# A change to a kernel

A Trainium2 kernel in Tile for eight cores. Each change is traced through the code before it is run; then its result is given, and at the end why.

## The reference

~~~python
import jax, jax.numpy as jnp
from jax import lax
import numpy as np
D_MODEL = 1024
BATCH = 1
SEQ = 1024
DEPTH = 1
CHUNK = 64
GMLP_BLOCK = 128
GMLP_WIDTH = D_MODEL
GMLP_GROUPS = 8
GMLP_GROUP_DIM = GMLP_WIDTH // GMLP_GROUPS
CONV_WIDTH = D_MODEL
CONV_K = 3
PEER_HEADS = 8
PEER_KEY_DIM = 256
PEER_HALF = PEER_KEY_DIM // 2
PEER_N_KEYS = 128
PEER_N_EXPERTS = PEER_N_KEYS * PEER_N_KEYS
PEER_TOPK = 16
PEER_TOKEN_BLOCK = 128
IN_COLS = 2 * GMLP_WIDTH + 3 * CONV_WIDTH + 2 * D_MODEL
DEEPNORM_ALPHA = (2.0 * DEPTH) ** 0.25
DEEPNORM_BETA = (8.0 * DEPTH) ** -0.25
LN_EPS = 1e-5
kernel_name = "hybrid_gmlp_shortconv_peer_deepnorm_adaln"
def _layer_norm(x, g=None, b=None):
    xf = x.astype(jnp.float32)
    mu = jnp.mean(xf, axis=-1, keepdims=True)
    var = jnp.mean(jnp.square(xf - mu), axis=-1, keepdims=True)
    y = (xf - mu) * lax.rsqrt(var + LN_EPS)
    if g is not None:
        y = y * g.astype(jnp.float32) + b.astype(jnp.float32)
    return y.astype(x.dtype)
def _adaln(x, shift, scale):
    return _layer_norm(x) * (1 + scale[:, None, :]) + shift[:, None, :]
def _gmlp_mixer(u, v, ln_g, ln_b, w_s, b_s):
    bsz, seq, _ = v.shape
    u = jax.nn.gelu(u)
    v = _layer_norm(jax.nn.gelu(v), ln_g, ln_b)
    pos = jnp.arange(GMLP_BLOCK)
    mask = (pos[None, :] // CHUNK) <= (pos[:, None] // CHUNK)
    w = jnp.where(mask[None], w_s, 0)
    vb = v.reshape(bsz, seq // GMLP_BLOCK, GMLP_BLOCK, GMLP_GROUPS, GMLP_GROUP_DIM)
    mixed = jnp.einsum('gij,bnjgc->bnigc', w, vb) + b_s.T[None, None, :, :, None]
    return u * mixed.reshape(bsz, seq, GMLP_WIDTH)
def _short_conv_mixer(g_b, g_c, z, conv_w):
    seq = z.shape[1]
    zc = jnp.pad(g_c * z, ((0, 0), (CONV_K - 1, 0), (0, 0)))
    y = sum(zc[:, k:k + seq] * conv_w[k] for k in range(CONV_K))
    return g_b * y
def _peer(h, w_q, sub_keys, expert_u, expert_v):
    bsz, seq, d = h.shape
    xt = h.reshape((bsz * seq) // PEER_TOKEN_BLOCK, PEER_TOKEN_BLOCK, d)
    def block(xb):
        t = xb.shape[0]
        q = (xb @ w_q).reshape(t, PEER_HEADS, 2, PEER_HALF)
        s = jnp.einsum('thpd,hpkd->thpk', q, sub_keys).astype(jnp.float32)
        s1, i1 = lax.top_k(s[:, :, 0], PEER_TOPK)
        s2, i2 = lax.top_k(s[:, :, 1], PEER_TOPK)
        cand_s = (s1[..., :, None] + s2[..., None, :]).reshape(t, PEER_HEADS, PEER_TOPK * PEER_TOPK)
        cand_i = (i1[..., :, None] * PEER_N_KEYS + i2[..., None, :]).reshape(t, PEER_HEADS, PEER_TOPK * PEER_TOPK)
        top_s, sel = lax.top_k(cand_s, PEER_TOPK)
        idx = jnp.take_along_axis(cand_i, sel, axis=-1)
        gate = jax.nn.softmax(top_s, axis=-1).astype(xb.dtype)
        u = jnp.take(expert_u, idx, axis=0)
        act = jax.nn.gelu(jnp.einsum('thkd,td->thk', u, xb))
        v = jnp.take(expert_v, idx, axis=0)
        return jnp.einsum('thk,thkd->td', gate * act, v)
    return lax.map(block, xt).reshape(bsz, seq, d)
def setup_float32(seed: int = 0) -> dict:
    key = jax.random.key(0)
    ks = jax.random.split(key, 24)
    nrm = lambda k, shape, s: jax.random.normal(k, shape, jnp.float32) * s
    L, D = DEPTH, D_MODEL
    gate_bias = jnp.concatenate([jnp.zeros((2 * D,)), jnp.ones((D,))] * 2)
    return {
        "x": nrm(ks[0], (BATCH, SEQ, D), 1.0),
        "c": nrm(ks[1], (BATCH, D), 1.0),
        "w_cond": nrm(ks[2], (L, D, 6 * D), 0.5 * D ** -0.5),
        "b_cond": gate_bias[None] + nrm(ks[3], (L, 6 * D), 0.02),
        "w_in": nrm(ks[4], (L, D, IN_COLS), D ** -0.5),
        "gmlp_ln_g": 1.0 + nrm(ks[5], (L, GMLP_WIDTH), 0.05),
        "gmlp_ln_b": nrm(ks[6], (L, GMLP_WIDTH), 0.02),
        "w_spatial": nrm(ks[7], (L, GMLP_GROUPS, GMLP_BLOCK, GMLP_BLOCK), GMLP_BLOCK ** -0.5),
        "b_spatial": 1.0 + nrm(ks[8], (L, GMLP_GROUPS, GMLP_BLOCK), 0.1),
        "conv_w": nrm(ks[9], (L, CONV_K, CONV_WIDTH), CONV_K ** -0.5),
        "p_a": nrm(ks[10], (L, GMLP_WIDTH, D), DEEPNORM_BETA * GMLP_WIDTH ** -0.5),
        "p_b": nrm(ks[11], (L, CONV_WIDTH, D), DEEPNORM_BETA * CONV_WIDTH ** -0.5),
        "w_o": nrm(ks[12], (L, D, D), DEEPNORM_BETA * D ** -0.5),
        "ln1_g": 1.0 + nrm(ks[13], (L, D), 0.05),
        "ln1_b": nrm(ks[14], (L, D), 0.02),
        "w_q_peer": nrm(ks[15], (L, D, PEER_HEADS * PEER_KEY_DIM), D ** -0.5),
        "sub_keys": nrm(ks[16], (L, PEER_HEADS, 2, PEER_N_KEYS, PEER_HALF), PEER_HALF ** -0.5),
        "expert_u": nrm(ks[17], (L, PEER_N_EXPERTS, D), D ** -0.5),
        "expert_v": nrm(ks[18], (L, PEER_N_EXPERTS, D), DEEPNORM_BETA),
        "ln2_g": 1.0 + nrm(ks[19], (L, D), 0.05),
        "ln2_b": nrm(ks[20], (L, D), 0.02),
    }
def reference_float32(x, c, w_cond, b_cond, w_in, gmlp_ln_g, gmlp_ln_b, w_spatial, b_spatial,
              conv_w, p_a, p_b, w_o, ln1_g, ln1_b, w_q_peer, sub_keys, expert_u,
              expert_v, ln2_g, ln2_b):
    o_v = GMLP_WIDTH
    o_b = 2 * GMLP_WIDTH
    o_c = o_b + CONV_WIDTH
    o_z = o_c + CONV_WIDTH
    o_ga = o_z + CONV_WIDTH
    o_gb = o_ga + D_MODEL
    for l in range(DEPTH):
        mod = jax.nn.silu(c) @ w_cond[l] + b_cond[l]
        sh1, sc1, g1, sh2, sc2, g2 = jnp.split(mod, 6, axis=-1)
        h = _adaln(x, sh1, sc1)
        proj = h @ w_in[l]
        y_a = _gmlp_mixer(proj[..., :o_v], proj[..., o_v:o_b], gmlp_ln_g[l], gmlp_ln_b[l],
                          w_spatial[l], b_spatial[l])
        y_b = _short_conv_mixer(proj[..., o_b:o_c], proj[..., o_c:o_z], proj[..., o_z:o_ga],
                                conv_w[l])
        merged = (jax.nn.sigmoid(proj[..., o_ga:o_gb]) * (y_a @ p_a[l])
                  + jax.nn.sigmoid(proj[..., o_gb:]) * (y_b @ p_b[l]))
        mix = merged @ w_o[l]
        x = _layer_norm(DEEPNORM_ALPHA * x + g1[:, None, :] * mix, ln1_g[l], ln1_b[l])
        h2 = _adaln(x, sh2, sc2)
        ffn = _peer(h2, w_q_peer[l], sub_keys[l], expert_u[l], expert_v[l])
        x = _layer_norm(DEEPNORM_ALPHA * x + g2[:, None, :] * ffn, ln2_g[l], ln2_b[l])
    return x
_drawn_inputs = setup_float32
def setup_float32(seed=0):
    import zlib
    import numpy as np
    out = dict(_drawn_inputs(seed))
    spreads = {}
    factors = {'gmlp_ln_b': 4.299, 'ln2_b': 2.951}
    for name, (base, spread) in spreads.items():
        noise = np.random.default_rng([zlib.crc32(name.encode()), seed]).standard_normal(out[name].shape)
        drawn = base * np.exp(spread * noise) if base else spread * noise
        out[name] = __import__('jax').numpy.asarray(drawn.astype(out[name].dtype))
    for name, factor in factors.items():
        out[name] = (out[name] * factor).astype(out[name].dtype)
    return out
def setup_inputs():
    return {k: jnp.asarray(v).astype(jnp.bfloat16) for k, v in setup_float32(0).items()}
def reference(**inputs):
    out = reference_float32(**{k: v.astype(jnp.float32) for k, v in inputs.items()})
    return jax.tree.map(lambda v: v.astype(jnp.bfloat16), out)
~~~

## The kernel

This version passes the check below. Parts that the changes do not touch are left out, as marked.

~~~python
import math
from concourse import mybir
import concourse.bass as bass
bf = mybir.dt.bfloat16
f32 = mybir.dt.float32
u32 = mybir.dt.uint32
i32 = mybir.dt.int32
ALU = mybir.AluOpType
AF = mybir.ActivationFunctionType
AX = mybir.AxisListType
RG = [list(range(8))]
CORES = ("core_a", "core_b", "hbm")
ALPHA = 2.0 ** 0.25
EPS = 1e-5
KB = 1024
def input_shard_spec():
    return {
        "x": (None, CORES, None),
        "w_cond": (None, None, CORES),
        "b_cond": (None, CORES),
        "gmlp_ln_g": (None, CORES),
        "gmlp_ln_b": (None, CORES),
# ... lines 23 to 30 left out
def kernel(tc, ins, outs):
    nc = tc.nc
    out = outs[0]
    V, S, G, T = nc.vector, nc.scalar, nc.gpsimd, nc.tensor
    pid = nc.sync.partition_id()
    with (
        tc.sbuf_pool(name="big", bufs=1) as big,
        tc.sbuf_pool(name="small", bufs=1) as sm,
        tc.psum_pool(name="ps", bufs=1) as ps,
    ):
        def B(name, shape, dt, off):
            return big.tile(shape, dt, name=name, offset=int(off))
        def mm_tile(name="mm"):
            return ps.tile([128, 512], f32, name=name, tag="mm", bufs=4)
        def aux_tile(shape, dt, name="aux"):
            return ps.tile(shape, dt, name=name, tag="aux", bufs=2)
        def dma(o, i):
            return tc.keep_in_program_order(nc.sync.dma_start(out=o, in_=i))
        pin = tc.keep_in_program_order
        def gate(dst, src):
            tc.keep_in_program_order(G.tensor_copy(dst, src))
        x_own = sm.tile([128, 1024], bf, name="x_own")
        dma(x_own[:], ins["x"][0])
        rows_c = sm.tile([8, 128], bf, name="rows_c")
        dma(rows_c[:], ins["c"][0].rearrange("(k p) -> k p", p=128))
        rows = sm.tile([11, 128], bf, name="rows")
        w_cond = B("w_cond", [128, 8, 768], bf, 174 * KB)
        wc_src = ins["w_cond"][0].rearrange("(k p) c -> p k c", p=128)
        dma(w_cond[:, 0:4, :], wc_src[:, 0:4, :])
        dma(rows[0:6, :], ins["b_cond"][0].rearrange("(k p) -> k p", p=128))
        dma(w_cond[:, 4:8, :], wc_src[:, 4:8, :])
        dma(rows[6:9, :], ins["conv_w"][0])
        dma(rows[9:10, :], ins["gmlp_ln_g"][:])
        dma(rows[10:11, :], ins["gmlp_ln_b"][:])
        w_in = {}
        def load_w(n, sec):
            w_in[n] = B("w_" + n, [128, 8, 128], bf, 160 * KB + 2 * KB * sec)
            return w_in[n], ins["w_in"][0, :, bass.ds(pid * 128 + sec * 1024, 128)].rearrange("(k p) c -> p k c", p=128)
        t_, src_ = load_w("u", 0)
        dma(t_[:], src_)
        wsp = sm.tile([128, 128], bf, name="wsp")
        bs_b = sm.tile([128, 128], bf, name="bs_b")
        pa = B("pa", [128, 8, 1024], bf, 64 * KB)
        pb = B("pb", [128, 8, 1024], bf, 80 * KB)
        wo = B("wo", [128, 8, 1024], bf, 128 * KB)
        iota_p = sm.tile([128, 1], i32, name="iota_p")
        G.iota(iota_p[:], pattern=[[0, 1]], base=0, channel_multiplier=1)
        iota_f = sm.tile([128, 128], bf, name="iota_f")
        G.iota(iota_f[:], pattern=[[1, 128]], base=0, channel_multiplier=0,
               allow_small_or_imprecise_dtypes=True)
        ip_f = sm.tile([128, 1], f32, name="ip_f")
        V.tensor_copy(ip_f[:], iota_p[:])
        ident = sm.tile([128, 128], bf, name="ident")
        V.tensor_scalar(ident[:], iota_f[:], ip_f[:], None, ALU.is_equal)
        neghalf = sm.tile([128, 8], f32, name="neghalf")
        V.memset(neghalf[:], -0.5)
        warm = sm.tile([128, 1], f32, name="warm")
        S.activation(warm[:], neghalf[:, 0:1], AF.Gelu_apprx_tanh)
        def rsqrt(o, var, n, name):
            ve = sm.tile([128, n], f32, name=name + "_ve")
            V.tensor_scalar(ve[:], var, EPS, None, ALU.add)
            G.tensor_tensor(o, ve[:], neghalf[:, 0:n], ALU.pow)
        def ln_aggr(st, name):
            mv = sm.tile([128, 2], f32, name=name + "_mv")
            V.bn_aggr(mv[:], st[:])
            rstd = sm.tile([128, 1], f32, name=name + "_rs")
            rsqrt(rstd[:], mv[:, 1:2], 1, name)
            return mv, rstd
        st0 = sm.tile([128, 2, 6], f32, name="st0")
# ... lines 100 to 104 left out
        lnT = sm.tile([128, 8, 128], bf, name="lnT")
# ... lines 106 to 113 left out
        cT = sm.tile([128, 8], f32, name="cT")
        V.tensor_copy(cT[:], cTp[:])
        th = sm.tile([128, 8], f32, name="th")
        S.activation(th[:], cT[:], AF.Tanh, scale=0.5)
        sc_f = sm.tile([128, 8], f32, name="sc_f")
        V.scalar_tensor_tensor(sc_f[:], th[:], 1.0, cT[:], ALU.add, ALU.mult)
        sc_b = sm.tile([128, 8, 2], bf, name="sc_b")
        V.tensor_copy(sc_b[:, :, 0], sc_f[:])
        V.tensor_tensor(sc_b[:, :, 1], sc_f[:], sc_b[:, :, 0], ALU.subtract)
        smallT = sm.tile([128, 11], f32, name="smallT")
        modp = aux_tile([128, 6, 2, 2], f32)
        for h in range(2):
            for j in range(6):
                for k in range(4):
                    T.matmul(modp[:, j, h, :], lhsT=w_cond[:, 4 * h + k, j * 128:(j + 1) * 128],
                             rhs=sc_b[:, 4 * h + k, :], start=(k == 0), stop=(k == 3))
            if h == 0:
                smp = aux_tile([128, 11], bf)
                T.transpose(smp[:], rows[:], ident[0:11, 0:11])
                V.tensor_copy(smallT[:], smp[:])
        mod_s = sm.tile([128, 6], f32, name="mod_s")
        V.tensor_reduce(mod_s[:], modp[:].rearrange("p j a b -> p j (a b)"), AX.X, ALU.add)
        mod_loc = sm.tile([128, 6], f32, name="mod_loc")
        V.scalar_tensor_tensor(mod_loc[:], mod_s[:], 0.5, smallT[:, 0:6], ALU.mult, ALU.add)
        mod_all = sm.tile([128, 48], f32, name="mod_all")
        with tc.collective(replica_groups=RG, shared_outs=[lnh[0][:], mod_all[:], lnh[1][:]], sems=3) as cc:
            def gather_ln(m):
                return cc.remote_dma_broadcast_einops(
                    lnh[m][:].rearrange("p r k t -> p r (k t)"),
                    lnT[:, 4 * m:4 * m + 4, :].rearrange("p k t -> p (k t)"),
                    remote_sem=cc.sems[2 * m], repeat="R p f -> S p R f")
            i0 = gather_ln(0)
            i1 = cc.remote_dma_broadcast_einops(mod_all[:].rearrange("p (r f) -> p r f", r=8), mod_loc[:],
                                                remote_sem=cc.sems[1], repeat="R p f -> S p R f")
            i2 = gather_ln(1)
            cc.wait_inc(cc.sems[0], i0, acquire=[lnh[0][:]])
            cc.wait_inc(cc.sems[1], i1, acquire=[mod_all[:]])
            cc.wait_inc(cc.sems[2], i2, acquire=[lnh[1][:]])
        for n, sec in (("v", 1), ("c", 3), ("z", 4), ("b", 2), ("ga", 5), ("gb", 6)):
            t_, src_ = load_w(n, sec)
            if n == "v":
                tc.keep_in_program_order(V.tensor_copy(t_[0:1, 0, 0:1], mod_loc[0:1, 0:1]))
            dma(t_[:], src_)
            if n == "v":
                dma(wsp[:], ins["w_spatial"][0, 0])
                dma(bs_b[:], ins["b_spatial"][0].to_broadcast([128, 128]))
        un = [B(f"un{i}", [128, 1024], bf, 96 * KB + 2 * KB * i) for i in range(16)]
        usrc = ins["expert_u"][0].rearrange("(i p) d -> i p d", p=128)
        for i in range(3):
            dma(un[i][:], usrc[i])
        scp = sm.tile([128, 2, 8], f32, name="scp")
        V.tensor_scalar(scp[:, 0, :], mod_all[:, 8:16], 1.0, None, ALU.add)
        V.tensor_scalar(scp[:, 1, :], mod_all[:, 32:40], 1.0, None, ALU.add)
        hT = B("hT", [128, 8, 1024], bf, 144 * KB)
        for k in range(8):
            o_ = hT[:, k, :].rearrange("p (r t) -> p r t", r=8)
            if k in (3, 6):
                S.activation(o_, lnh[k // 4][:, :, k % 4, :], AF.Identity, bias=mod_all[:, k:k + 1], scale=scp[:, 0, k:k + 1])
            else:
                V.tensor_scalar(o_, lnh[k // 4][:, :, k % 4, :], scp[:, 0, k:k + 1], mod_all[:, k:k + 1], ALU.mult, ALU.add)
        identf = sm.tile([128, 128], f32, name="identf")
        G.tensor_copy(identf[:], ident[:])
        ones_f = sm.tile([128, 128], f32, name="ones_f")
        G.memset(ones_f[:], 1.0)
        ones_b = sm.tile([128, 128], bf, name="ones_b")
# ... lines 179 to 188 left out
        vst = sm.tile([128, 8, 6], f32, name="vst")
        for h in range(2):
            pv = mm_tile()
            for b4 in range(4):
                tb = 4 * h + b4
                for k in range(8):
                    T.matmul(pv[:, b4 * 128:(b4 + 1) * 128], lhsT=hT[:, k, tb * 128:(tb + 1) * 128],
                             rhs=w_in["v"][:, k, :], start=(k == 0), stop=(k == 7))
            S.activation(v_g[:, 4 * h:4 * h + 4, :].rearrange("p b c -> p (b c)"), pv[:], AF.Gelu_apprx_tanh)
            for b4 in range(4):
                V.bn_stats(vst[:, 4 * h + b4, :], v_g[:, 4 * h + b4, :])
        vst_all = B("vst_all", [128, 8, 48], f32, 21.5 * KB)
        with tc.collective(replica_groups=RG, shared_outs=[vst_all[:]], sems=1) as cc:
            inc = cc.remote_dma_broadcast_einops(vst_all[:], vst[:].rearrange("p b s -> p (b s)"),
                                                 remote_sem=cc.sems[0], repeat="R p f -> S p R f")
            cc.wait_inc(cc.sems[0], inc, acquire=[vst_all[:]])
        for g_ in range(2):
            if g_ == 0:
                gate(pa[0:1, 0, 0:1], vst_all[0:1, 0, 0:1])
            dma(pa[:, 4 * g_:4 * g_ + 4, :], ins["p_a"][0].rearrange("(k p) c -> p k c", p=128)[:, 4 * g_:4 * g_ + 4, :])
        for g_ in range(2):
            dma(pb[:, 4 * g_:4 * g_ + 4, :], ins["p_b"][0].rearrange("(k p) c -> p k c", p=128)[:, 4 * g_:4 * g_ + 4, :])
        last_mm = [None]
        def projT(n):
            res = []
            for h in range(2):
                p_ = mm_tile()
                for k in range(8):
                    last_mm[0] = T.matmul(p_[:], lhsT=w_in[n][:, k, :], rhs=hT[:, k, h * 512:(h + 1) * 512],
                                          start=(k == 0), stop=(k == 7))
                res.append(p_)
            return res
        wtp = aux_tile([128, 128], bf)
        pin(T.transpose(wtp[:], wsp[:], ident[:]))
        wT = sm.tile([128, 128], bf, name="wT")
        pin(V.tensor_copy(wT[:], wtp[:]))
        V.memset(wT[64:128, 0:64], 0.0)
        g1r = B("g1r", [128, 1024], f32, 178 * KB)
        for h in range(2):
            dg = B(f"dg{h}", [128, 4, 128], f32, (174 + 2 * h) * KB)
            for b4 in range(4):
                pin(V.tensor_scalar(dg[:, b4, :], identf[:], mod_all[:, 16 + 4 * h + b4:17 + 4 * h + b4], 0.5,
                                    ALU.mult, ALU.mult))
            gp = mm_tile()
            T.matmul(gp[:], lhsT=ones_f[:], rhs=dg[:].rearrange("p b c -> p (b c)"), start=True, stop=True)
            S.copy(g1r[:, h * 512:(h + 1) * 512], gp[:])
        zc = B("zc", [128, 1026], f32, 14 * KB)
        V.memset(zc[:, 0:2], 0.0)
        vmv = sm.tile([128, 8, 2], f32, name="vmv")
        va = vst_all[:].rearrange("p r (b s) -> p r b s", b=8)
        vcp = B("vcp", [128, 8, 48], f32, 18.25 * KB)
        V.tensor_copy(vcp[:].rearrange("p b (r s) -> p b r s", r=8), va.rearrange("p r b s -> p b r s"))
        for tb in range(8):
            V.bn_aggr(vmv[:, tb, :], vcp[:, tb, :])
        vrs = sm.tile([128, 8], f32, name="vrs")
        rsqrt(vrs[:], vmv[:, :, 1], 8, "vln")
        v_n = B("v_n", [128, 8, 128], bf, 4 * KB)
        for tb in range(8):
            V.tensor_scalar(v_n[:, tb, :], v_g[:, tb, :], vmv[:, tb, 0:1], vrs[:, tb:tb + 1],
                            ALU.subtract, ALU.mult)
        c_s = B("c_s", [128, 1024], f32, 10 * KB)
        for h, p_ in enumerate(projT("c")):
            S.copy(c_s[:, h * 512:(h + 1) * 512], p_[:])
        for h, p_ in enumerate(projT("z")):
            pin(V.tensor_tensor(zc[:, 2 + h * 512:2 + (h + 1) * 512], p_[:], c_s[:, h * 512:(h + 1) * 512], ALU.mult))
        rsp = aux_tile([128, 128], f32)
        with tc.issue_after(last_mm[0].ins):
            T.matmul(rsp[:], lhsT=ones_b[:], rhs=wT[:], start=True, stop=True)
        tci = B("tci", [128, 128], f32, 23.25 * KB)
        V.scalar_tensor_tensor(tci[:], rsp[:], smallT[:, 10:11], bs_b[:], ALU.mult, ALU.add)
        y1 = B("y1", [128, 1024], f32, 10 * KB)
        V.tensor_scalar(y1[:], zc[:, 0:1024], smallT[:, 6:7], None, ALU.mult)
        V.scalar_tensor_tensor(y1[:], zc[:, 1:1025], smallT[:, 7:8], y1[:], ALU.mult, ALU.add)
        V.scalar_tensor_tensor(y1[:], zc[:, 2:1026], smallT[:, 8:9], y1[:], ALU.mult, ALU.add)
        y_a = B("y_a", [128, 1024], bf, 8 * KB)
        for h in range(2):
            pm_ = mm_tile()
            for b4 in range(4):
                T.matmul(pm_[:, b4 * 128:(b4 + 1) * 128], lhsT=v_n[:, 4 * h + b4, :], rhs=wT[:],
                         start=True, stop=True)
            mx = B(f"mx{h}", [128, 4, 128], f32, 2 * KB * h)
            V.scalar_tensor_tensor(mx[:], pm_[:].rearrange("p (b i) -> p b i", b=4), smallT[:, 9:10],
                                   tci[:].unsqueeze(1).to_broadcast([128, 4, 128]), ALU.mult, ALU.add)
            V.tensor_tensor(y_a[:, h * 512:(h + 1) * 512], mx[:].rearrange("p b i -> p (b i)"),
                            u_g[:, h * 512:(h + 1) * 512], ALU.mult)
        def a2a(src, dst):
            with tc.collective(replica_groups=RG, shared_outs=[dst], sems=1) as cc:
                inc = cc.remote_dma_broadcast_einops(dst, src, remote_sem=cc.sems[0],
                                                     rearrange="R p S f -> S p R f")
                cc.wait_inc(cc.sems[0], inc, acquire=[dst])
        def rx(n, off):
            return B("rx_" + n, [128, 8, 128], bf, off)
        v3 = lambda t: t[:].rearrange("p (s f) -> p s f", s=8)
# ... lines 282 to 284 left out
        for h, p_ in enumerate(projT("b")):
            V.tensor_tensor(y_b[:, h * 512:(h + 1) * 512], p_[:], y1[:, h * 512:(h + 1) * 512], ALU.mult)
        a2a(v3(y_b), yb_r[:])
        gate(wo[0:1, 0, 0:1], yb_r[0:1, 0, 0:1])
        for g_ in range(2):
            dma(wo[:, 4 * g_:4 * g_ + 4, :], ins["w_o"][0].rearrange("(k p) c -> p k c", p=128)[:, 4 * g_:4 * g_ + 4, :])
        ta = B("ta", [128, 1024], bf, 4 * KB)
        tb_ = B("tb_", [128, 1024], bf, 6 * KB)
        for n, t_, r_ in (("ga", ta, ta_r), ("gb", tb_, tb_r)):
            for h, p_ in enumerate(projT(n)):
                S.activation(t_[:, h * 512:(h + 1) * 512], p_[:], AF.Tanh, scale=0.5)
            a2a(v3(t_), r_[:])
        ln1g = B("ln1g", [128, 1024], bf, 182 * KB)
        ln1b = B("ln1b", [128, 1024], bf, 184 * KB)
        gate(ln1g[0:1, 0:1], tb_r[0:1, 0, 0:1])
        dma(ln1g[:], ins["ln1_g"][:].to_broadcast([128, 1024]))
        dma(ln1b[:], ins["ln1_b"][:].to_broadcast([128, 1024]))
        wq = B("wq", [128, 8, 256], bf, 160 * KB)
        dma(wq[:], ins["w_q_peer"][0].rearrange("(k p) c -> p k c", p=128))
        skn = sm.tile([128, 2, 128], bf, name="skn")
        dma(skn[:], ins["sub_keys"][0, 0].rearrange("p k d -> k p d"))
        rowl = sm.tile([8, 2, 128], bf, name="rowl")
        dma(rowl[:, 0, :], ins["ln2_g"][0].rearrange("(c f) -> c f", f=128))
        dma(rowl[:, 1, :], ins["ln2_b"][0].rearrange("(c f) -> c f", f=128))
        for i in range(3, 16):
            dma(un[i][:], usrc[i])
# ... lines 311 to 327 left out
        st1 = sm.tile([128, 4, 6], f32, name="st1")
        st2 = sm.tile([128, 2, 6], f32, name="st2")
        HALF = [slice(0, 512), slice(512, 1024)]
        QUART = [slice(256 * n, 256 * n + 256) for n in range(4)]
# ... lines 332 to 349 left out
        h2T = sm.tile([128, 8, 128], bf, name="lnT")
# ... lines 351 to 361 left out
        with tc.collective(replica_groups=RG, shared_outs=[h2h[m][:] for m in range(4)], sems=4) as cc:
# ... lines 363 to 366 left out
            for m in range(4):
                cc.wait_inc(cc.sems[m], incs[m], acquire=[h2h[m][:]])
        def h2a(h, k):
            return h2h[k // 2][:, 4 * h:4 * h + 4, k % 2, :]
        vt = B("vt", [128, 16, 1024], bf, 32 * KB)
# ... lines 372 to 376 left out
        skT = sm.tile([128, 2, 128], bf, name="skT")
# ... lines 378 to 404 left out
        for i in range(16):
            up = ps.tile([128, 8, 128], bf, name="up", tag=("aux", "g")[i % 2], bufs=2)
# ... lines 407 to 413 left out
        iota_e = B("iota_e", [128, 128, 8], bf, 172 * KB)
        pin(G.iota(iota_e[:], pattern=[[1, 128], [0, 8]], base=0, channel_multiplier=0,
                   allow_small_or_imprecise_dtypes=True))
        NEG = -3.0e38
        tv = sm.tile([128, 16, 16], f32, name="tv")
        ti = sm.tile([128, 16, 16], u32, name="ti")
        s2 = sm.tile([128, 128], f32, name="s2", bufs=2)
        def top16(vals, idx, src, tmp):
            V.max(out=vals[:, 0:8], in_=src)
            V.max_index(out=idx[:, 0:8], in_max=vals[:, 0:8], in_values=src)
            V.match_replace(out=tmp, in_to_replace=vals[:, 0:8], in_values=src, imm_value=NEG)
            V.max(out=vals[:, 8:16], in_=tmp)
            V.max_index(out=idx[:, 8:16], in_max=vals[:, 8:16], in_values=tmp)
        for hp in range(16):
            s2 = sm.tile([128, 128], f32, name="s2", bufs=2)
            top16(tv[:, hp, :], ti[:, hp, :], s_sb[:, hp, :], s2[:])
        tif = sm.tile([128, 16, 16], bf, name="tif")
# ... lines 431 to 446 left out
        cv = sm.tile([128, 8, 16], f32, name="cv")
        cpos = sm.tile([128, 8, 16], u32, name="cpos")
        for h in range(8):
            s2 = sm.tile([128, 128], f32, name="s2", bufs=2)
# ... lines 451 to 454 left out
        es = sm.tile([128, 8], f32, name="es")
        V.tensor_reduce(es[:], ex[:], AX.X, ALU.add)
        er = sm.tile([128, 8], f32, name="er")
        V.reciprocal(er[:], es[:])
        lists = sm.tile([128, 3, 128], bf, name="lists")
# ... lines 460 to 462 left out
        scr = iter(range(6))
        def SC(name, dt):
            return B(name, [128, 128], dt, 16 * KB + 512 * next(scr))
        def ib(name, a, s1, o1, s2_=None, o2=None):
            t = SC(name, u32)
            if o2 is None:
                V.tensor_scalar(t[:], a, s1, None, o1)
            else:
                V.tensor_scalar(t[:], a, s1, s2_, o1, o2)
            return t
# ... lines 473 to 479 left out
        ab = sm.tile([128, 2, 128], bf, name="ab")
# ... lines 481 to 498 left out
        lT_loc = sm.tile([128, 3, 128], bf, name="lT_loc")
        V.tensor_copy(lT_loc[:], ltp[:])
        lT = sm.tile([128, 3, 128], bf, name="lT")
        with tc.collective(replica_groups=RG, shared_outs=[lT[:]], sems=1) as cc:
            inc = cc.remote_dma_broadcast_einops(
                lT[:].rearrange("p s t -> p (s t)"), lT_loc[:].rearrange("p s t -> p (s t)"),
                remote_sem=cc.sems[0], rearrange="R (S q) f -> S (R q) f")
            cc.wait_inc(cc.sems[0], inc, acquire=[lT[:]])
        gs_t = {}
        def g_block(q, b8):
            if b8 == 0:
                gs_t[q] = B(f"gs{q % 2}", [128, 8, 16, 32], bf, (144 + 8 * (q % 2)) * KB)
            gs = gs_t[q]
            oh = B(f"oh{b8 % 2}", [128, 2, 128, 8], bf, (164 + 4 * (b8 % 2)) * KB)
            t0 = 32 * q + 8 * b8
            br = lambda s_: lT[:, s_, t0:t0 + 8].unsqueeze(1).to_broadcast([128, 128, 8])
            V.tensor_tensor(oh[:, 0, :, :], iota_e[:], br(1), ALU.is_equal)
            V.tensor_tensor(oh[:, 1, :, :], iota_e[:], br(0), ALU.is_equal)
            V.tensor_tensor(oh[:, 1, :, :], oh[:, 1, :, :], br(2), ALU.mult)
            for b4 in range(2):
                gp = ps.tile([128, 4, 128], f32, name="g", tag="g", bufs=2)
                for t in range(4):
                    m_ = T.matmul(gp[:, t, :], lhsT=oh[:, 0, :, 4 * b4 + t], rhs=oh[:, 1, :, 4 * b4 + t],
                                  start=True, stop=True)
                    if q == 3:
                        pin(m_)
                tt = 8 * b8 + 4 * b4
                S.copy(gs[:].rearrange("p s i t -> p (s i) t")[:, :, tt:tt + 4], gp[:].rearrange("p t e -> p e t"))
        def g_exchange(q):
            gr = B(f"gr{q}", [128, 8, 16, 32], bf, 8 * q * KB)
            a2a(gs_t[q][:].rearrange("p s i t -> p s (i t)"), gr[:].rearrange("p r i t -> p r (i t)"))
            return gr
# ... lines 531 to 544 left out
        x1c = B("x1c", [128, 8, 128], f32, 64 * KB)
        for j in range(8):
            dma(x1c[:, j, :], x1[16 * j:16 * j + 16, :].rearrange("t (c f) -> t c f", c=8))
        pm_i = sm.tile([128, 1], i32, name="pm_i")
        pin(V.tensor_scalar(pm_i[:], iota_p[:], 15, 3, ALU.bitwise_and, ALU.logical_shift_left))
        pm = sm.tile([128, 8], f32, name="pm")
# ... lines 551 to 558 left out
        pt_i = sm.tile([128, 1], i32, name="pt_i")
        V.tensor_scalar(pt_i[:], iota_p[:], 3, None, ALU.logical_shift_right)
        pt_f = sm.tile([128, 1], f32, name="pt_f")
# ... lines 562 to 564 left out
        iota_c = sm.tile([8, 128], bf, name="iota_c")
        G.iota(iota_c[:], pattern=[[0, 16], [1, 8]], base=0, channel_multiplier=0, allow_small_or_imprecise_dtypes=True)
        e8 = sm.tile([8, 128], bf, name="e8")
# ... lines 568 to 571 left out
        ln2c = B("ln2c", [128, 2, 128], f32, 85.5 * KB)
        V.tensor_copy(ln2c[:], lnp[:])
        g2x = B("g2x", [128, 16, 8], f32, 84 * KB)
        V.tensor_copy(g2x[:], mod_all[:, 40:48].unsqueeze(1).to_broadcast([128, 16, 8]))
        g2p = aux_tile([128, 128], f32)
        T.matmul(g2p[:], lhsT=g2x[:].rearrange("p t c -> p (t c)"), rhs=identf[:], start=True, stop=True)
        g2c = B("g2c", [128, 128], f32, 86.5 * KB)
        V.tensor_copy(g2c[:], g2p[:])
        ov = out[0].rearrange("(r j p2) (c f) -> j (p2 c) r f", r=8, j=8, c=8)
        y = B("y", [128, 8, 128], f32, 90 * KB)
        mve = sm.tile([128, 8, 3], f32, name="mve")
        def gated(j):
            gr = g_recv[j // 2]
            wj = B(f"wj{j % 2}", [128, 16, 8, 16], bf, (178 + 4 * (j % 2)) * KB)
            for i0, i1 in ((0, 12), (12, 16)) if j == 0 else ((0, 16),):
                V.tensor_tensor(wj[:, i0:i1], act[:, i0:i1, :, 16 * j:16 * j + 16],
                                gr[:, :, i0:i1, 16 * (j % 2):16 * (j % 2) + 16].rearrange("p r i t -> p i r t"), ALU.mult)
            return wj
        last = [None, None]
        def values(wj, pf, i0, i1, ns=(0, 1)):
            for i in range(i0, i1):
                for n in ns:
                    m_ = T.matmul(pf[n][:], lhsT=wj[:, i, :, :].rearrange("p r t -> p (r t)"),
                                  rhs=vt[:, i, HALF[n]], start=(i == 0), stop=(i == 15))
                    pin(m_)
        def exchange(j, pf, n0=0, n1=2):
            part = B(f"part{j % 2}", [128, 1024], bf, (68 + 2 * (j % 2)) * KB) if n0 == 0 else last[0]
            rc = B(f"rc{j % 2}", [128, 8, 128], bf, (72 + 2 * (j % 2)) * KB) if n0 == 0 else last[1]
            last[:] = [part, rc]
            if n1 - n0 == 2:
                S.copy(part[:, 0:512], pf[0][:])
                V.tensor_copy(part[:, 512:1024], pf[1][:])
            else:
                c0 = 512 * n0
                S.copy(part[:, c0:c0 + 256], pf[n0][:, 0:256])
                V.tensor_copy(part[:, c0 + 256:c0 + 512], pf[n0][:, 256:512])
            if j < 7:
                with tc.collective(replica_groups=RG, shared_outs=[rc[:]], sems=1) as cc:
                    inc = cc.remote_dma_broadcast_einops(rc[:], part[:].rearrange("p (c f) -> p c f", c=8),
                                                         remote_sem=cc.sems[0], rearrange="R (S t) c f -> S (t c) R f")
                    cc.wait_inc(cc.sems[0], inc, acquire=[rc[:]])
                return rc
            cs = slice(4 * n0, 4 * n1)
            with tc.collective(replica_groups=RG, shared_outs=[rc[:, cs, :]], sems=1) as cc:
                inc = cc.remote_dma_broadcast_einops(rc[:, cs, :].rearrange("p c f -> p (c f)"),
                                                     part[:, 512 * n0:512 * n1], remote_sem=cc.sems[0],
                                                     rearrange="R (S t) f -> S (R t) f")
                cc.wait_inc(cc.sems[0], inc, acquire=[rc[:, cs, :]])
            return rc
        def residual(j, rc):
            if j < 7:
                acc = B(f"acc{j % 2}", [128, 4, 128], f32, (94 + 0.5 * 0) * KB)
                V.tensor_tensor(acc[:], rc[:, 0:4, :], rc[:, 4:8, :], ALU.add)
                V.tensor_tensor(acc[:, 0:2, :], acc[:, 0:2, :], acc[:, 2:4, :], ALU.add)
                V.tensor_tensor(y[:, j, :], acc[:, 0, :], acc[:, 1, :], ALU.add)
                V.tensor_tensor(y[:, j, :], y[:, j, :], g2c[:], ALU.mult)
            else:
                pr = aux_tile([128, 128], f32)
                for c in range(8):
                    pin(T.matmul(pr[:], lhsT=sel[:, c, :], rhs=rc[:, c, :], start=(c == 0), stop=(c == 7)))
                V.tensor_tensor(y[:, j, :], pr[:], g2c[:], ALU.mult)
            V.scalar_tensor_tensor(y[:, j, :], x1c[:, j, :], ALPHA, y[:, j, :], ALU.mult, ALU.add)
            st = sm.tile([128, 6], f32, name="stf", bufs=2)
            V.bn_stats(st[:], y[:, j, :])
            V.bn_aggr(mve[:, j, 0:2], st[:])
            V.scalar_tensor_tensor(mve[:, j, 2:3], mve[:, j, 0:1], mve[:, j, 0:1], mve[:, j, 1:2], ALU.mult, ALU.add)
        def last_norm(j0, j1, b):
            n = j1 - j0
            mp = aux_tile([128, n, 3], f32)
            pin(T.matmul(mp[:].rearrange("p j s -> p (j s)"), lhsT=blk[:],
                         rhs=mve[:, j0:j1, :].rearrange("p j s -> p (j s)"), start=True, stop=True))
            ms = sm.tile([128, n, 3], f32, name=f"ms{b}")
            V.tensor_copy(ms[:], mp[:])
            vr = sm.tile([128, n], f32, name=f"vr{b}")
            V.tensor_tensor(vr[:], ms[:, :, 0], ms[:, :, 0], ALU.mult)
            V.scalar_tensor_tensor(vr[:], ms[:, :, 2], EPS, vr[:], ALU.add, ALU.subtract)
            rs = sm.tile([128, n], f32, name=f"rsf{b}")
            pin(G.tensor_tensor(rs[:], vr[:], neghalf[:, 0:n], ALU.pow))
            fin = B(f"fin{b}", [128, n, 128], bf, 76 * KB + 256 * b)
            fa = B(f"fa{b}", [128, 8, n, 128], bf, (166 + 2 * (b % 4) if b else 160) * KB)
            for j in range(j0, j1):
                V.scalar_tensor_tensor(y[:, j, :], y[:, j, :], ms[:, j - j0, 0:1], ln2c[:, 0, :],
                                       ALU.subtract, ALU.mult)
            for j in range(j0, j1):
                V.scalar_tensor_tensor(fin[:, j - j0, :], y[:, j, :], rs[:, j - j0:j - j0 + 1], ln2c[:, 1, :],
                                       ALU.mult, ALU.add)
            with tc.collective(replica_groups=RG, shared_outs=[fa[:]], sems=1) as cc:
                inc = cc.remote_dma_broadcast_einops(fa[:].rearrange("p r j f -> p r (j f)"),
                                                     fin[:].rearrange("p j f -> p (j f)"), remote_sem=cc.sems[0],
                                                     repeat="R p f -> S p R f")
                cc.wait_inc(cc.sems[0], inc, acquire=[fa[:]])
            for j in range(j0, j1):
                dma(ov[j], fa[:, :, j - j0, :])
        wj = gated(0)
        rc = None
        for j in range(8):
            cur, rc0 = wj, rc
            pf = [mm_tile(), mm_tile()]
            if j == 7:
                values(cur, pf, 0, 10, (0,))
                residual(6, rc0)
                values(cur, pf, 10, 16, (0,))
                exchange(7, pf, 0, 1)
                values(cur, pf, 0, 16, (1,))
                rc = exchange(7, pf, 1, 2)
                last_norm(6, 7, 6)
                break
            values(cur, pf, 0, 8)
            wj = gated(j + 1)
            if j > 0:
                residual(j - 1, rc0)
            if j < 2:
                g_block(3, 2 * j)
            values(cur, pf, 8, 12)
            if j < 2:
                g_block(3, 2 * j + 1)
            values(cur, pf, 12, 16)
            rc = exchange(j, pf)
            if j == 1:
                g_recv.append(g_exchange(3))
            elif j == 2:
                last_norm(0, 2, 0)
            elif j > 2:
                last_norm(j - 1, j, j - 1)
        residual(7, rc)
        last_norm(7, 8, 7)
~~~

## The check

Each version is built for the chip and then run in the instruction-level simulator with its race detector on. The run must end, and the outputs must be finite and agree with the reference within bounds. A version can fail by a data race, a semaphore race, a deadlock, NaN or inf, wrong values, a read of memory that it has not written, or a refusal by the build. The simulator fills memory that was never written with NaN and refuses most reads of bytes that still belong to an earlier tile. Tile gives a tile its slot at its first write; tiles of one tag take their slots in the order in which the code first writes them, while other ready work may be reordered; a deadlock over slots is found when the kernel is built.

## Change 1, to the kernel above

~~~diff
--- before.py
+++ after.py
@@ -47,6 +47,10 @@
         def dma(o, i):
             return tc.keep_in_program_order(nc.sync.dma_start(out=o, in_=i))
         pin = tc.keep_in_program_order
+        class Pinned:
+            def __getattr__(self, name):
+                return lambda *a, **k: pin(getattr(V, name)(*a, **k))
+        PV = Pinned()
         def gate(dst, src):
             tc.keep_in_program_order(G.tensor_copy(dst, src))
         x_own = sm.tile([128, 1024], bf, name="x_own")
@@ -223,15 +227,6 @@
         wT = sm.tile([128, 128], bf, name="wT")
         pin(V.tensor_copy(wT[:], wtp[:]))
         V.memset(wT[64:128, 0:64], 0.0)
-        g1r = B("g1r", [128, 1024], f32, 178 * KB)
-        for h in range(2):
-            dg = B(f"dg{h}", [128, 4, 128], f32, (174 + 2 * h) * KB)
-            for b4 in range(4):
-                pin(V.tensor_scalar(dg[:, b4, :], identf[:], mod_all[:, 16 + 4 * h + b4:17 + 4 * h + b4], 0.5,
-                                    ALU.mult, ALU.mult))
-            gp = mm_tile()
-            T.matmul(gp[:], lhsT=ones_f[:], rhs=dg[:].rearrange("p b c -> p (b c)"), start=True, stop=True)
-            S.copy(g1r[:, h * 512:(h + 1) * 512], gp[:])
         zc = B("zc", [128, 1026], f32, 14 * KB)
         V.memset(zc[:, 0:2], 0.0)
         vmv = sm.tile([128, 8, 2], f32, name="vmv")
@@ -249,13 +244,13 @@
         c_s = B("c_s", [128, 1024], f32, 10 * KB)
         for h, p_ in enumerate(projT("c")):
             S.copy(c_s[:, h * 512:(h + 1) * 512], p_[:])
-        for h, p_ in enumerate(projT("z")):
-            pin(V.tensor_tensor(zc[:, 2 + h * 512:2 + (h + 1) * 512], p_[:], c_s[:, h * 512:(h + 1) * 512], ALU.mult))
         rsp = aux_tile([128, 128], f32)
         with tc.issue_after(last_mm[0].ins):
             T.matmul(rsp[:], lhsT=ones_b[:], rhs=wT[:], start=True, stop=True)
         tci = B("tci", [128, 128], f32, 23.25 * KB)
         V.scalar_tensor_tensor(tci[:], rsp[:], smallT[:, 10:11], bs_b[:], ALU.mult, ALU.add)
+        for h, p_ in enumerate(projT("z")):
+            pin(V.tensor_tensor(zc[:, 2 + h * 512:2 + (h + 1) * 512], p_[:], c_s[:, h * 512:(h + 1) * 512], ALU.mult))
         y1 = B("y1", [128, 1024], f32, 10 * KB)
         V.tensor_scalar(y1[:], zc[:, 0:1024], smallT[:, 6:7], None, ALU.mult)
         V.scalar_tensor_tensor(y1[:], zc[:, 1:1025], smallT[:, 7:8], y1[:], ALU.mult, ALU.add)
@@ -294,6 +289,21 @@
             for h, p_ in enumerate(projT(n)):
                 S.activation(t_[:, h * 512:(h + 1) * 512], p_[:], AF.Tanh, scale=0.5)
             a2a(v3(t_), r_[:])
+        g1f = sm.tile([128, 8], f32, name="g1f")
+        V.tensor_scalar(g1f[:], mod_all[:, 16:24], 0.5, None, ALU.mult)
+        g1e = sm.tile([128, 8, 2], bf, name="g1e")
+        V.tensor_copy(g1e[:, :, 0], g1f[:])
+        V.tensor_tensor(g1e[:, :, 1], g1f[:], g1e[:, :, 0], ALU.subtract)
+        g1r = B("g1r", [128, 1024], f32, 178 * KB)
+        for h in range(2):
+            gp = aux_tile([128, 512], f32)
+            with tc.issue_after(last_mm[0].ins):
+                for b in range(4):
+                    for e in range(2):
+                        T.matmul(gp[:, b * 128:(b + 1) * 128],
+                                 lhsT=g1e[:, 4 * h + b, e:e + 1].to_broadcast([128, 128]), rhs=ident[:],
+                                 start=(e == 0), stop=(e == 1))
+            S.copy(g1r[:, h * 512:(h + 1) * 512], gp[:])
         ln1g = B("ln1g", [128, 1024], bf, 182 * KB)
         ln1b = B("ln1b", [128, 1024], bf, 184 * KB)
         gate(ln1g[0:1, 0:1], tb_r[0:1, 0, 0:1])
@@ -509,12 +519,13 @@
             if b8 == 0:
                 gs_t[q] = B(f"gs{q % 2}", [128, 8, 16, 32], bf, (144 + 8 * (q % 2)) * KB)
             gs = gs_t[q]
+            W = PV if q == 3 else V
             oh = B(f"oh{b8 % 2}", [128, 2, 128, 8], bf, (164 + 4 * (b8 % 2)) * KB)
             t0 = 32 * q + 8 * b8
             br = lambda s_: lT[:, s_, t0:t0 + 8].unsqueeze(1).to_broadcast([128, 128, 8])
-            V.tensor_tensor(oh[:, 0, :, :], iota_e[:], br(1), ALU.is_equal)
-            V.tensor_tensor(oh[:, 1, :, :], iota_e[:], br(0), ALU.is_equal)
-            V.tensor_tensor(oh[:, 1, :, :], oh[:, 1, :, :], br(2), ALU.mult)
+            W.tensor_tensor(oh[:, 0, :, :], iota_e[:], br(1), ALU.is_equal)
+            W.tensor_tensor(oh[:, 1, :, :], iota_e[:], br(0), ALU.is_equal)
+            W.tensor_tensor(oh[:, 1, :, :], oh[:, 1, :, :], br(2), ALU.mult)
             for b4 in range(2):
                 gp = ps.tile([128, 4, 128], f32, name="g", tag="g", bufs=2)
                 for t in range(4):
@@ -584,7 +595,7 @@
             gr = g_recv[j // 2]
             wj = B(f"wj{j % 2}", [128, 16, 8, 16], bf, (178 + 4 * (j % 2)) * KB)
             for i0, i1 in ((0, 12), (12, 16)) if j == 0 else ((0, 16),):
-                V.tensor_tensor(wj[:, i0:i1], act[:, i0:i1, :, 16 * j:16 * j + 16],
+                PV.tensor_tensor(wj[:, i0:i1], act[:, i0:i1, :, 16 * j:16 * j + 16],
                                 gr[:, :, i0:i1, 16 * (j % 2):16 * (j % 2) + 16].rearrange("p r i t -> p i r t"), ALU.mult)
             return wj
         last = [None, None]
@@ -600,11 +611,11 @@
             last[:] = [part, rc]
             if n1 - n0 == 2:
                 S.copy(part[:, 0:512], pf[0][:])
-                V.tensor_copy(part[:, 512:1024], pf[1][:])
+                PV.tensor_copy(part[:, 512:1024], pf[1][:])
             else:
                 c0 = 512 * n0
                 S.copy(part[:, c0:c0 + 256], pf[n0][:, 0:256])
-                V.tensor_copy(part[:, c0 + 256:c0 + 512], pf[n0][:, 256:512])
+                PV.tensor_copy(part[:, c0 + 256:c0 + 512], pf[n0][:, 256:512])
             if j < 7:
                 with tc.collective(replica_groups=RG, shared_outs=[rc[:]], sems=1) as cc:
                     inc = cc.remote_dma_broadcast_einops(rc[:], part[:].rearrange("p (c f) -> p c f", c=8),
@@ -621,39 +632,39 @@
         def residual(j, rc):
             if j < 7:
                 acc = B(f"acc{j % 2}", [128, 4, 128], f32, (94 + 0.5 * 0) * KB)
-                V.tensor_tensor(acc[:], rc[:, 0:4, :], rc[:, 4:8, :], ALU.add)
-                V.tensor_tensor(acc[:, 0:2, :], acc[:, 0:2, :], acc[:, 2:4, :], ALU.add)
-                V.tensor_tensor(y[:, j, :], acc[:, 0, :], acc[:, 1, :], ALU.add)
-                V.tensor_tensor(y[:, j, :], y[:, j, :], g2c[:], ALU.mult)
+                PV.tensor_tensor(acc[:], rc[:, 0:4, :], rc[:, 4:8, :], ALU.add)
+                PV.tensor_tensor(acc[:, 0:2, :], acc[:, 0:2, :], acc[:, 2:4, :], ALU.add)
+                PV.tensor_tensor(y[:, j, :], acc[:, 0, :], acc[:, 1, :], ALU.add)
+                PV.tensor_tensor(y[:, j, :], y[:, j, :], g2c[:], ALU.mult)
             else:
                 pr = aux_tile([128, 128], f32)
                 for c in range(8):
                     pin(T.matmul(pr[:], lhsT=sel[:, c, :], rhs=rc[:, c, :], start=(c == 0), stop=(c == 7)))
-                V.tensor_tensor(y[:, j, :], pr[:], g2c[:], ALU.mult)
-            V.scalar_tensor_tensor(y[:, j, :], x1c[:, j, :], ALPHA, y[:, j, :], ALU.mult, ALU.add)
+                PV.tensor_tensor(y[:, j, :], pr[:], g2c[:], ALU.mult)
+            PV.scalar_tensor_tensor(y[:, j, :], x1c[:, j, :], ALPHA, y[:, j, :], ALU.mult, ALU.add)
             st = sm.tile([128, 6], f32, name="stf", bufs=2)
-            V.bn_stats(st[:], y[:, j, :])
-            V.bn_aggr(mve[:, j, 0:2], st[:])
-            V.scalar_tensor_tensor(mve[:, j, 2:3], mve[:, j, 0:1], mve[:, j, 0:1], mve[:, j, 1:2], ALU.mult, ALU.add)
+            PV.bn_stats(st[:], y[:, j, :])
+            PV.bn_aggr(mve[:, j, 0:2], st[:])
+            PV.scalar_tensor_tensor(mve[:, j, 2:3], mve[:, j, 0:1], mve[:, j, 0:1], mve[:, j, 1:2], ALU.mult, ALU.add)
         def last_norm(j0, j1, b):
             n = j1 - j0
             mp = aux_tile([128, n, 3], f32)
             pin(T.matmul(mp[:].rearrange("p j s -> p (j s)"), lhsT=blk[:],
                          rhs=mve[:, j0:j1, :].rearrange("p j s -> p (j s)"), start=True, stop=True))
             ms = sm.tile([128, n, 3], f32, name=f"ms{b}")
-            V.tensor_copy(ms[:], mp[:])
+            PV.tensor_copy(ms[:], mp[:])
             vr = sm.tile([128, n], f32, name=f"vr{b}")
-            V.tensor_tensor(vr[:], ms[:, :, 0], ms[:, :, 0], ALU.mult)
-            V.scalar_tensor_tensor(vr[:], ms[:, :, 2], EPS, vr[:], ALU.add, ALU.subtract)
+            PV.tensor_tensor(vr[:], ms[:, :, 0], ms[:, :, 0], ALU.mult)
+            PV.scalar_tensor_tensor(vr[:], ms[:, :, 2], EPS, vr[:], ALU.add, ALU.subtract)
             rs = sm.tile([128, n], f32, name=f"rsf{b}")
             pin(G.tensor_tensor(rs[:], vr[:], neghalf[:, 0:n], ALU.pow))
             fin = B(f"fin{b}", [128, n, 128], bf, 76 * KB + 256 * b)
             fa = B(f"fa{b}", [128, 8, n, 128], bf, (166 + 2 * (b % 4) if b else 160) * KB)
             for j in range(j0, j1):
-                V.scalar_tensor_tensor(y[:, j, :], y[:, j, :], ms[:, j - j0, 0:1], ln2c[:, 0, :],
+                PV.scalar_tensor_tensor(y[:, j, :], y[:, j, :], ms[:, j - j0, 0:1], ln2c[:, 0, :],
                                        ALU.subtract, ALU.mult)
             for j in range(j0, j1):
-                V.scalar_tensor_tensor(fin[:, j - j0, :], y[:, j, :], rs[:, j - j0:j - j0 + 1], ln2c[:, 1, :],
+                PV.scalar_tensor_tensor(fin[:, j - j0, :], y[:, j, :], rs[:, j - j0:j - j0 + 1], ln2c[:, 1, :],
                                        ALU.mult, ALU.add)
             with tc.collective(replica_groups=RG, shared_outs=[fa[:]], sems=1) as cc:
                 inc = cc.remote_dma_broadcast_einops(fa[:].rearrange("p r j f -> p r (j f)"),
@@ -668,7 +679,9 @@
             cur, rc0 = wj, rc
             pf = [mm_tile(), mm_tile()]
             if j == 7:
-                values(cur, pf, 0, 10, (0,))
+                values(cur, pf, 0, 2, (0,))
+                last_norm(5, 6, 5)
+                values(cur, pf, 2, 10, (0,))
                 residual(6, rc0)
                 values(cur, pf, 10, 16, (0,))
                 exchange(7, pf, 0, 1)
@@ -676,22 +689,22 @@
                 rc = exchange(7, pf, 1, 2)
                 last_norm(6, 7, 6)
                 break
-            values(cur, pf, 0, 8)
             wj = gated(j + 1)
+            values(cur, pf, 0, 2)
+            if j == 3:
+                last_norm(0, 2, 0)
+            elif j > 3:
+                last_norm(j - 2, j - 1, j - 2)
+            if j < 2:
+                g_block(3, 2 * j)
+            values(cur, pf, 2, 9)
             if j > 0:
                 residual(j - 1, rc0)
             if j < 2:
-                g_block(3, 2 * j)
-            values(cur, pf, 8, 12)
-            if j < 2:
                 g_block(3, 2 * j + 1)
-            values(cur, pf, 12, 16)
+            values(cur, pf, 9, 16)
             rc = exchange(j, pf)
             if j == 1:
                 g_recv.append(g_exchange(3))
-            elif j == 2:
-                last_norm(0, 2, 0)
-            elif j > 2:
-                last_norm(j - 1, j, j - 1)
         residual(7, rc)
         last_norm(7, 8, 7)
~~~

### Trace

1. Hunks in order.
 - `Pinned`/`PV`: a wrapper that calls a vector op and passes its return to `pin`; no memory.
 - `g1r` block removed: drops `dg0`/`dg1` (174–178 KB), two `mm` tiles, four pinned vector ops per half, two `S.copy`.
 - `rsp`/`tci` moved above `projT("z")`; touches one `aux` bank, `tci` at 23.25 KB, and the meaning of `last_mm[0]`.
 - New `g1f`, `g1e` (small pool, 32 bytes of data each per partition), `g1r` at 178 KB, two `aux` tiles [128,512] f32, 16 bf16 matmuls.
 - `g_block`: `W = PV` for q=3, buffers `oh0/oh1`.
 - `gated`, `exchange`, `residual`, `last_norm`: vector ops pinned.
 - Main loop: `gated(j+1)` first, splits at 2 and 9, `last_norm` one trip later; `last_norm(5,6,5)` enters j=7.

2. Does `PV` resolve? `__getattr__` closes over `pin` and `V`, both local to `kernel` and bound earlier. The passing code already pins `tensor_copy`, `tensor_scalar` and `tensor_tensor` results; `bn_stats`, `bn_aggr` and `scalar_tensor_tensor` go the same way, and no printed line shows their return. `tensor_copy` and `tensor_tensor` use the same calling form, so nothing printed points to a failure.

3. `rsp` move. `last_mm[0]` is now the last matmul of `projT("c")`, since z has not been traced; it exists. `rsp` reads `ones_b` and `wT`; `wT` is completed by `V.memset(wT[64:128, 0:64], 0.0)` earlier in the code. `tci` is 512 bytes, 23.25–23.75 KB; `vst_all` is 8·48·4 = 1536 bytes, 21.5–23 KB. No overlap. `zc` is 4104 bytes from 14 KB, below `vcp` at 18.25 KB. `c_s` (10–14 KB) is read by the z products before `y1` takes the same bytes: the `zc` loop still precedes `y1`. Each access is ordered by tile tracking, so the move stands.

4. `g1r` space and lifetime. It is 1024·4 = 4 KB, 178–182 KB, over the old `w_cond` (174–186 KB), whose readers were the `modp` matmuls. `ln1g` starts at 182 KB. The old `g1r` lived from earlier to the same later use, so the new lifetime is inside the old one; the omitted receive offsets (lines 282–284) faced the longer lifetime already. The readers are in omitted lines, all after this point. `wj0` takes 178 KB only in the last phase.

5. Values. `g1f` = 0.5·`mod_all[:, 16:24]`, the same eight columns as `16 + 4*h + b4`. `g1e[:, :, 0]` is the bf16 rounding, `[:, :, 1]` the rounded remainder. For lhsT[p, m] = g[p] and rhs = ident, out[m, n] = sum over p of g[p]·I[p, n] = g[n], the same on all rows m. Old: ones times diag gives g[n] too. Two bf16 parts leave a relative error near 2^-17, far under the bf16 output.

6. Operand legality. lhsT is [128,1] broadcast to [128,128], step 0 along the free dimension; dim 0 still steps one row. The Trainium skill's tensor engine page gives fast weight load a column step from -1,023 to 1,024, which contains 0. Both operands are bf16 in SBUF; the output is 128 columns of a 2 KB bank. Legal.

7. Do the accumulation groups clobber each other? Groups b=0..3 share one bank. `start` at b=1 clears the bits of the whole bank, per the Trainium skill's PSUM page. If b=1,e=0 were issued between b=0,e=0 and b=0,e=1, the latter would overwrite the high part. In code order each group ends at e=1 before the next start: b0e0, b0e1, b1e0, b1e1. Could the scheduler swap them, since `g1e[:, :, 0]` is ready before `[:, :, 1]`? Two TensorE instructions on one bank keep queue order. Besides, all 16 are behind the last gb matmul through `issue_after(last_mm[0].ins)`, while `g1e` depends only on `mod_all`, received at the start. `modp` has a comparable shape with four-matmul groups, but the closing facts are the order and the readiness here.

8. `aux` slots. Sequence: `wtp`, `rsp`, gp h=0, gp h=1, later ones. Two slots; `wtp` is freed by the `wT` copy, `rsp` by `tci`, the gp tiles by `S.copy`. None of those readers waits on a later `aux` tile. The `mm` tag merely loses two tiles. The removed block also held no wait that another instruction needed: `dg` bytes had no other use shown.

9. Main loop, trip j=0. Vector: `gated(0)` before, then `gated(1)` into `wj1` (182–186 KB). PE: `values` 0–2, then `g_block(3,0)` matmuls, which need `oh0` from the vector engine. Vector needs nothing from later PE work: `oh0` waits for the q=2, b8=2 matmuls, earlier code. Then values 2–9, `g_block(3,1)`, values 9–16, `exchange(0)`. Two `g` banks are emptied by `S.copy`. The pinned order is the code order, and each dependence points backwards in it.

10. Trip j=1: `gated(2)` writes `wj0`, read by `values` of j=0, all issued earlier. `residual(0)` waits for rc0. b8=2,3 complete `gs3`, then `g_exchange(3)`. `gated(6)`, the first reader of `g_recv[3]`, is at j=5. `gated(2)` and `gated(4)` need entries 1 and 2, whose appends are in omitted lines, as before.

11. Trip j=3: `last_norm(0,2,0)` reads `mve` 0 and 1, written by `residual(0)` at j=1 and `residual(1)` at j=2. j=4: `last_norm(2,3,2)` after `residual(2)` at j=3. j=5, 6 do norms 3, 4; j=7 does 5 after `residual(5)` at j=6, then 6 after `residual(6)`, and finally 7. All of 0..7 are covered once. The pinned `blk` matmul at PE position 2 waits for `mve` from the previous trip only, so no PE–vector cycle forms.

12. Could a delayed `fa` meet live bytes? `fa0` is 160–164 KB (old `wq`). `fa2` 170, `fa3` 172, `fa4` 166, `fa5` 168 KB, 2 KB each, over `oh0/oh1` (164–172) and `iota_e` (172–174), last read at j=1. `fa6` returns to `fa2`'s bytes at j=7 and `fa7` to `fa3`'s; the earlier `dma(ov[j], ...)` reads are tracked and the collective lists `shared_outs=[fa[:]]`. `fin` slots are distinct: 76 KB + 256·b.

13. `rc` and `part` alternate: `residual(j-1)` reads the other parity than `exchange(j)` writes. At j=7, `exchange(7)` first writes rc1 after `residual(6)` read rc0. `pr`, and `mp` 5, 6, 7, rotate over two `aux` banks, each freed by a pinned vector read that follows its matmul. Collectives keep one code order on all eight cores.

14. Weighing: no certain fault was found. The riskiest new access is the pair accumulation of `gp` in one bank, closed by `start=(e == 0), stop=(e == 1)` inside the b loop and the TensorE queue order. Next is the pinned vector order, closed by its backward-pointing dependences. The forecast is that the version passes.

Verdict before the run: it passes the check (chance of passing: 85 in 100).

### Result

The version passed the check.

## Why change 1 passed

A near version gave wrong values:

~~~text
AssertionError: relative error 3.138697e-01 > 2e-2
assert 0.3138697011603286 < 0.02
~~~

From that version to this one (the hunks that bear on the fault; 8 others are left out):

~~~diff
--- before.py
+++ after.py
@@ -133,9 +136,4 @@
                 T.transpose(smp[:], rows[:], ident[0:11, 0:11])
                 V.tensor_copy(smallT[:], smp[:])
-        g1p = aux_tile([128, 128], f32)
-        for k in range(8):
-            for e in range(2):
-                T.matmul(g1p[:], lhsT=sc_b[:, k, e:e + 1].to_broadcast([128, 128]), rhs=w_cond[:, k, 256:384],
-                         start=(k == 0 and e == 0), stop=(k == 7 and e == 1))
         mod_s = sm.tile([128, 6], f32, name="mod_s")
         V.tensor_reduce(mod_s[:], modp[:].rearrange("p j a b -> p j (a b)"), AX.X, ALU.add)
@@ -143,6 +141,4 @@
         V.scalar_tensor_tensor(mod_loc[:], mod_s[:], 0.5, smallT[:, 0:6], ALU.mult, ALU.add)
         mod_all = sm.tile([128, 48], f32, name="mod_all")
-        g1l = B("g1l", [128, 128], f32, 31 * KB)
-        V.tensor_scalar(g1l[:], g1p[:], 0.25, None, ALU.mult)
         with tc.collective(replica_groups=RG, shared_outs=[lnh[0][:], mod_all[:], lnh[1][:]], sems=3) as cc:
             def gather_ln(m):
@@ -165,5 +161,4 @@
             if n == "v":
                 dma(wsp[:], ins["w_spatial"][0, 0])
-                dma(bc_b[:], ins["b_cond"][0, 256:384].unsqueeze(0).to_broadcast([128, 128]))
                 dma(bs_b[:], ins["b_spatial"][0].to_broadcast([128, 128]))
         un = [B(f"un{i}", [128, 1024], bf, 96 * KB + 2 * KB * i) for i in range(16)]
@@ -212,10 +207,4 @@
                                                  remote_sem=cc.sems[0], repeat="R p f -> S p R f")
             cc.wait_inc(cc.sems[0], inc, acquire=[vst_all[:]])
-        g1r = B("g1r", [128, 1024], f32, 178 * KB)
-        V.scalar_tensor_tensor(g1l[:], bc_b[:], 0.5, g1l[:], ALU.mult, ALU.add)
-        with tc.collective(replica_groups=RG, shared_outs=[g1r[:]], sems=1) as cc:
-            inc = cc.remote_dma_broadcast_einops(g1r[:].rearrange("p (r f) -> p r f", r=8), g1l[:],
-                                                 remote_sem=cc.sems[0], repeat="R p f -> S p R f")
-            cc.wait_inc(cc.sems[0], inc, acquire=[g1r[:]])
         for g_ in range(2):
             if g_ == 0:
@@ -301,4 +290,19 @@
                 S.activation(t_[:, h * 512:(h + 1) * 512], p_[:], AF.Tanh, scale=0.5)
             a2a(v3(t_), r_[:])
+        g1f = sm.tile([128, 8], f32, name="g1f")
+        V.tensor_scalar(g1f[:], mod_all[:, 16:24], 0.5, None, ALU.mult)
+        g1e = sm.tile([128, 8, 2], bf, name="g1e")
+        V.tensor_copy(g1e[:, :, 0], g1f[:])
+        V.tensor_tensor(g1e[:, :, 1], g1f[:], g1e[:, :, 0], ALU.subtract)
+        g1r = B("g1r", [128, 1024], f32, 178 * KB)
+        for h in range(2):
+            gp = aux_tile([128, 512], f32)
+            with tc.issue_after(last_mm[0].ins):
+                for b in range(4):
+                    for e in range(2):
+                        T.matmul(gp[:, b * 128:(b + 1) * 128],
+                                 lhsT=g1e[:, 4 * h + b, e:e + 1].to_broadcast([128, 128]), rhs=ident[:],
+                                 start=(e == 0), stop=(e == 1))
+            S.copy(g1r[:, h * 512:(h + 1) * 512], gp[:])
         ln1g = B("ln1g", [128, 1024], bf, 182 * KB)
         ln1b = B("ln1b", [128, 1024], bf, 184 * KB)
~~~

What separates the two versions is which conditioning columns become `g1r`. In the shard spec, `"w_cond": (None, None, CORES)` cuts 6144 columns into 768 per core, so core r owns the 128-column blocks 6r to 6r+5. The gather into `mod_all` as `"p (r f) -> p r f"` restores natural order, and g1 is columns 2048–3071, blocks 16–23. The passing version reads `mod_all[:, 16:24]`, halves it and spreads it over the rows. The code's sharding decides the case.

The near version skipped that order. Every core computed `w_cond[:, k, 256:384]` and `b_cond[0, 256:384]`, local block 2, which is global block 6r+2: 2, 8, 14, 20, 26, 32, 38, 44. It gathered them as slots r of `g1r`, where slot r needs block 16+r. The two are equal only if 5r = 14, so all eight slots are wrong: seven hold parts of other modulation vectors, and slot 3 holds g1's block 20 where block 19 belongs. The scaling itself was right: 0.25 on twice silu, 0.5 on the bias. Finite values and no race fit the message's relative error 0.3139; the message names no tensor. The eight left-out hunks were not run apart from this repair, but the wrong columns alone make every slot of `g1r` wrong.

On a chip. No chip run of this version is shown, and a pass in the simulator leaves that open.

The trace in hindsight. The forecast was right. Step 5 decided it: `mod_all[:, 16:24]` holds the same eight columns as the removed diagonal code, and ones times diagonal equals broadcast times identity.

One step is false in a side remark. Step 8 says "`dg` bytes had no other use shown", but `w_cond` spans 174–186 KB and covers `dg` at 174–178 KB, as step 4 had stated; its readers are the early `modp` matmuls. Step 11's "from the previous trip only" is also loose: at j=3 `mve` 0 comes from j=1, two trips back, as the same step says; it is still earlier, so no cycle follows.

Step 4 rests on left-out readers of `g1r` and left-out receive offsets; step 9 on the left-out q=2 calls; step 10 on left-out `g_recv` appends. The pass settles, in the simulator, the doubt of step 2 about pinned returns and the legality of the step-0 weights in step 6.

To carry over. When a change computes a modulation vector from a core's own shard instead of the gathered one, work out which global columns the local slice holds on each core before checking scales or ordering.
